# A change to a kernel

A Trainium2 kernel in Tile. Each change is traced through the code before it is run; then its result is given, and at the end why.

## The inputs

From the reference program:

~~~python
D_MODEL = 1024
BATCH = 1
SEQ = 1024
DEPTH = 2
GRID_W = 64
CTX_LEN = 256
EPS = 1e-6
LRU_WIDTH = D_MODEL
LRU_HEADS = 8
LRU_HEAD_DIM = LRU_WIDTH // LRU_HEADS
LRU_C = 8.0
CONV_W = 4
CONV_LEFT = 2
FNET_WIDTH = D_MODEL
FNET_GROUPS = 4
FNET_GROUP_DIM = FNET_WIDTH // FNET_GROUPS
EVEN_IN = 2 * (LRU_WIDTH + FNET_WIDTH)
EVEN_MIX = LRU_WIDTH + FNET_WIDTH
RET_HEADS = 4
RET_QK_DIM = D_MODEL // RET_HEADS
RET_V_DIM = 2 * D_MODEL // RET_HEADS
RET_QK = RET_HEADS * RET_QK_DIM
RET_MIX = RET_HEADS * RET_V_DIM
ODD_IN = 2 * RET_QK + 2 * RET_MIX
CHUNK = 128
ROPE_THETA = 10000.0
ROPE_FREQS = RET_QK_DIM // 4
kernel_name = 'hybrid_rglru_fourier_retention_prefix_trunk'
_drawn_inputs = setup_inputs
def setup_inputs(seed: int = 0):
    key = jax.random.key(seed)
    ks = jax.random.split(key, 21)
    n_even = (DEPTH + 1) // 2
    n_odd = DEPTH // 2
    f32 = jnp.float32
    def nrm(k, shape, scale):
        return scale * jax.random.normal(k, shape, f32)
    u = jax.random.uniform(ks[16], (n_even, 2, LRU_WIDTH), f32, 0.9, 0.999)
    a = u ** (1.0 / LRU_C)
    base_lg = jnp.log1p(-jnp.exp2(-5.0 - jnp.arange(RET_HEADS, dtype=f32)))
    return {
        'x': nrm(ks[0], (BATCH, SEQ, D_MODEL), 1.0),
        'c': nrm(ks[1], (BATCH, D_MODEL), 1.0),
        'ctx': nrm(ks[2], (BATCH, CTX_LEN, D_MODEL), 1.0),
        'c_ctx': nrm(ks[3], (D_MODEL,), 1.0),
        'mod_w': nrm(ks[4], (DEPTH, D_MODEL, 3 * D_MODEL), D_MODEL ** -0.5),
        'mod_b': nrm(ks[5], (DEPTH, 3 * D_MODEL), 0.01),
        'pre_g': 1.0 + nrm(ks[6], (DEPTH, D_MODEL), 0.02),
        'post_g': 1.0 + nrm(ks[7], (DEPTH, D_MODEL), 0.02),
        'mix_w_in': nrm(ks[8], (n_even, D_MODEL, EVEN_IN), D_MODEL ** -0.5),
        'mix_w_out': nrm(ks[9], (n_even, EVEN_MIX, D_MODEL), EVEN_MIX ** -0.5),
        'conv_w': nrm(ks[10], (n_even, CONV_W, LRU_WIDTH), CONV_W ** -0.5),
        'conv_b': nrm(ks[11], (n_even, LRU_WIDTH), 0.01),
        'lru_wa': nrm(ks[12], (n_even, 2, LRU_HEADS, LRU_HEAD_DIM, LRU_HEAD_DIM), LRU_HEAD_DIM ** -0.5),
        'lru_ba': nrm(ks[13], (n_even, 2, LRU_WIDTH), 0.01),
        'lru_wx': nrm(ks[14], (n_even, 2, LRU_HEADS, LRU_HEAD_DIM, LRU_HEAD_DIM), LRU_HEAD_DIM ** -0.5),
        'lru_bx': nrm(ks[15], (n_even, 2, LRU_WIDTH), 0.01),
        'lru_lam': jnp.log(a) - jnp.log1p(-a),
        'fnet_w': nrm(ks[17], (n_even, FNET_GROUPS, FNET_GROUP_DIM, FNET_GROUP_DIM), FNET_GROUP_DIM ** -0.5),
        'ret_w_in': nrm(ks[18], (n_odd, D_MODEL, ODD_IN), D_MODEL ** -0.5),
        'ret_w_out': nrm(ks[19], (n_odd, RET_MIX, D_MODEL), RET_MIX ** -0.5),
        'ret_log_gamma': base_lg * jnp.exp(nrm(ks[20], (n_odd, 2, RET_HEADS), 0.05)),
    }
def setup_inputs(seed=0):
    import zlib
    import numpy as np
    out = dict(_drawn_inputs(seed))
    spreads = {}
    factors = {'post_g': 2.754, 'conv_b': 4.414, 'lru_ba': 30.412, 'lru_bx': 8.0}
    for name, (base, spread) in spreads.items():
        noise = np.random.default_rng([zlib.crc32(name.encode()), seed]).standard_normal(out[name].shape)
        drawn = base * np.exp(spread * noise) if base else spread * noise
        out[name] = jnp.asarray(drawn.astype(out[name].dtype))
    for name, factor in factors.items():
        out[name] = (out[name] * factor).astype(out[name].dtype)
    return out
~~~

## The kernel

This version passes the check below. Parts that the changes do not touch are left out, as marked.

~~~python
from contextlib import ExitStack
import numpy as np
import concourse.bass as bass
import concourse.tile as tile
from concourse import mybir
F32 = mybir.dt.float32
F32R = mybir.dt.float32r
AF = mybir.ActivationFunctionType
ALU = mybir.AluOpType
AX = mybir.AxisListType
PSUM = bass.MemoryType.PSUM
DRAM = bass.MemoryType.DRAM
P = 128
D = 1024
T = 1024
TC = 256
NT = T + TC
KT = D // P
EPS = 1e-6
H = 4
NCH = T // P
OW0, OW1, OWE, OWF = [120, 140, 120, 150]
SBB = 9
# ... lines 24 to 26 left out
GT = "aux"
# ... lines 28 to 40 left out
SPB = 4
XI = 4
CHUNKS = [(256, 512), (768, 512), (0, 256)]
def build(nc, tc, I, out, dbg=None):
# ... lines 45 to 47 left out
def _build(ctx, nc, tc, I, out, dbg):
    def mm(o, a, b, start, stop):
        nc.tensor.matmul(o, lhsT=a, rhs=b, start=start, stop=stop)
    def low(o, x, h, eng=None):
        hh = h.bitcast(F32)
        if eng is nc.gpsimd:
            nc.gpsimd.tensor_tensor(out=o, in0=x, in1=hh, op=ALU.subtract)
        else:
            nc.vector.tensor_tensor(out=o, in0=x, in1=hh, op=ALU.subtract)
    def split(x, h, l, he="a", le="v"):
        if he == "a":
            nc.scalar.copy(h, x)
        else:
            nc.vector.tensor_copy(h, x)
        low(l, x, h, nc.gpsimd if le == "g" else None)
    def acc3(o, ah, al, bh, bl, start, stop):
        mm(o, ah, bh, start, False)
        mm(o, ah, bl, False, False)
        mm(o, al, bh, False, stop)
    def pool(name, bufs=1, side=None, space=None):
        kw = dict(name=name, bufs=bufs)
        if side:
            kw["side"] = side
        if space:
            kw["space"] = space
        if space is not DRAM:
            kw["reuse_waits"] = "tile"
        return tc.alloc_tile_pool(**kw)
# ... lines 76 to 79 left out
    qk_d = dram.tile([H, P, NCH, 512], F32, name="qk_d")
    qs_d = dram.tile([H, NCH, P, 768], F32, name="qs_d")
    k_d = dram.tile([H, 10, P, 256], F32, name="k_d")
    v_d = dram.tile([H, 10, P, 2, 512], F32, name="v_d")
    g_d = dram.tile([H, P, NCH, 4, P], F32, name="g_d")
    s_d = dram.tile([H, P, 1024], F32, name="s_d")
# ... lines 86 to 110 left out
    def softplus():
# ... lines 112 to 115 left out
        nc.scalar.activation(t[2], t[1], AF.Exp, scale=-1.0)
# ... lines 117 to 129 left out
    def mod_flush():
        while late:
            late.pop(0)()
    def mod_cols(l, parts, f, pl=None):
        a = ps.tile([P, 512], F32, tag="aux", name="mod_a", bufs=4)
# ... lines 135 to 151 left out
        def columns():
            c = ps.tile([P, 512], F32, tag="aux", name="mod_c", bufs=4)
# ... lines 154 to 164 left out
        late.append(columns)
    def rstd_into(r, ss):
        nc.scalar.activation(r, ss, AF.Sqrt, bias=eps_t, scale=1.0 / D)
        nc.vector.reciprocal(r, r)
    def rstd_cols(ss, cn, res, dg, wait=1):
        n = cn // P
        o = ps.tile([P, 512], F32, tag="aux", name="ssb", bufs=4)
        for i in range(n):
            for k, a in enumerate(ss):
                mm(o[:, i:i + 1], a[:, i * P:(i + 1) * P], ones[:, 0:1], k == 0, k == len(ss) - 1)
        r = cp.tile([P, 4], F32, tag="rcol", name="rcol", bufs=2)
        rstd_into(r[:, :n], o[:, :n])
        for i in range(n):
            nc.scalar.activation(dg[:, i * P:(i + 1) * P], ident, AF.Copy, scale=r[:, i:i + 1])
        for _ in range(wait):
            yield
        b = ps.tile([P, 512], F32, tag="aux", name="rbc", bufs=4)
# ... lines 182 to 196 stand in the diff
        raw = wp.tile([P, 8, P], F32, tag="wr", name="wr", bufs=WRB)
        wh = wp.tile([P, 8, P], F32R, tag="wh", name="wh", bufs=2)
        wl = wp.tile([P, 8, P], F32R, tag="wl", name="wl", bufs=2)
        if off:
            with tc.high_priority(offset=off):
                nc.sync.dma_start(raw, src)
                split(raw, wh, wl, le=le)
        else:
            nc.sync.dma_start(raw, src)
# ... lines 206 to 212 stand in the diff
        c0, cn = CHUNKS[ci]
        for f in range(KT):
            nc.sync.dma_start(xr[f][:, c0:c0 + cn], I["cT"][:, f, :] if c0 == 0 else I["xT"][:, f, c0 - TC:c0 - TC + cn])
    def stats(ci):
        c0, cn = CHUNKS[ci]
        o = ps.tile([P, 512], F32, tag="aux", name="ss", bufs=4)
        for f in range(KT):
            sq = sp.tile([P, 512], F32, tag="sq", name="sq", bufs=4)
            nc.scalar.activation(sq[:, :cn], xr[f][:, c0:c0 + cn], AF.Square)
            mm(o[:, :cn], ones, sq[:, :cn], f == 0, f == KT - 1)
        rstd_into(rs[:, c0:c0 + cn], o[:, :cn])
    def normed(f, ci):
        c0, cn = CHUNKS[ci]
        x = xr[f][:, c0:c0 + cn]
        nc.vector.tensor_tensor(out=x, in0=x, in1=rs[:, c0:c0 + cn], op=ALU.mult)
    def make_h(f, ci):
        c0, cn = CHUNKS[ci]
        s = slice(c0, c0 + cn)
        hh, hl = hx[f][ci]
        j = 1 if c0 == 0 else 0
        x = xr[f][:, s]
        nc.scalar.activation(x, x, AF.Identity, bias=sh[:, 0, f, j:j + 1], scale=gs[:, 0, f, j:j + 1])
        split(x, hh, hl, he="a" if ci == 0 else "v", le="v" if ci == 1 else "g")
    for ci in range(3):
# ... lines 237 to 240 left out
    for ci in range(3):
# ... lines 242 to 246 left out
    pre = [(0, ci, ps.tile([P, 512], F32, tag="mm", name="pj", bufs=4)) for ci in range(3)]
    pre.append((1, 0, ps.tile([P, 512], F32, tag="mm", name="pj", bufs=4)))
    for f in range(KT + LAG):
        if f < KT:
            mod_cols(0, (0, 1), f, sp)
        if 0 < f <= KT:
            late.pop(0)()
# ... lines 254 to 259 left out
        if k >= 0:
            for t, ci, o in pre:
                acc3(o[:, :CHUNKS[ci][1]], w2[t][0][:, k, :], w2[t][1][:, k, :], *hx[k][ci], k == 0, k == KT - 1)
    sp.release()
    def first_tile(t):
        wh, wl = w2[t]
        for ci, (c0, cn) in enumerate(CHUNKS):
# ... lines 267 to 269 left out
            else:
                o = ps.tile([P, 512], F32, tag="mm", name="pj", bufs=4)
                for k in range(KT):
                    acc3(o[:, :cn], wh[:, k, :], wl[:, k, :], *hx[k][ci], k == 0, k == KT - 1)
            yield c0, cn, o
    def gemm(wh, wl, xs, chunks, name, kouter=False, tag="mm"):
        os_ = [ps.tile([P, 512], F32, tag="mm", name=name, bufs=4) for _ in chunks] if kouter else None
        if kouter:
            for k in range(KT):
                for o, ci in zip(os_, chunks):
                    acc3(o[:, :CHUNKS[ci][1]], wh[:, k, :], wl[:, k, :], *xs[k][ci], k == 0, k == KT - 1)
        for i, ci in enumerate(chunks):
            c0, cn = CHUNKS[ci]
            if kouter:
                o = os_[i]
            else:
                o = ps.tile([P, 512], F32, tag=tag, name=name, bufs=4)
                for k in range(KT):
                    acc3(o[:, :cn], wh[:, k, :], wl[:, k, :], *xs[k][ci], k == 0, k == KT - 1)
            yield c0, cn, o
    def proj0(n, off, kouter=False, tag="mm"):
        if n in (0, 16):
            yield from first_tile(n // 16)
            return
        wh, wl = wtile(I["win"][n], off)
        yield from gemm(wh, wl, hx, range(3), "pj", kouter, tag)
    lq = pool("lrub", side="right")
    lp = pool("lru", side="right")
# ... lines 298 to 308 left out
    def channel_mats(g):
# ... lines 310 to 313 left out
        pc = ps.tile([P, 2, 256], F32, tag="aux", name="cwp", bufs=4)
# ... lines 315 to 320 left out
        nc.scalar.copy(f_, pc)
        split(f_, h_, l_)
        return f_, h_, l_
    def four_z(n):
# ... lines 325 to 327 left out
        for c0, cn, o in proj0(n, OW0):
            d0 = T + 1 if c0 == 0 else c0 - TC
            nc.scalar.copy(z[:, d0:d0 + cn], o[:, :cn])
# ... lines 331 to 334 left out
        for c0, cn, o in proj0(16 + n, OW1, tag=GT):
# ... lines 336 to 340 left out
    def mod_next():
        mod_flush()
        mod_cols(*rest.pop(0))
    def lru_in(n):
# ... lines 345 to 348 left out
        for c0, cn, o in proj0(n, OW1):
            d0 = c0 + 2 if c0 == 0 else c0 + 4
            nc.scalar.copy(xa[:, d0:d0 + cn], o[:, :cn])
# ... lines 352 to 356 left out
    def lru_conv(n, xa):
# ... lines 358 to 368 left out
        split(z, zh, zl, he="v")
# ... lines 370 to 373 left out
    for n in range(8):
# ... lines 375 to 377 left out
        split(gr, gh, gl, he="v")
# ... lines 379 to 386 left out
        for d in range(2):
            for gi, dst in ((0, r[d]), (1, b[d])):
                for (z0, cn), (c0, _) in zip(ZCH, CHUNKS):
                    o = ps.tile([P, 512], F32, tag="aux", name="pg", bufs=4)
                    acc3(o[:, :cn], gh[:, 2 * d + gi, :], gl[:, 2 * d + gi, :], zh[:, z0:z0 + cn], zl[:, z0:z0 + cn], True, True)
                    intab(nc.scalar.activation(dst[:, c0:c0 + cn], o[:, :cn], AF.Sigmoid, bias=lrub[:, gi, d, n:n + 1], scale=1.0))
# ... lines 393 to 397 left out
        for d in range(2):
            intab(nc.scalar.activation(t[d], r[d], AF.Tanh, scale=sp8[:, d, n:n + 1]))
# ... lines 400 to 422 left out
    def stage(cn):
        return stg.tile([P, 512], F32, tag="st", name="st", bufs=12)[:, :cn]
    def load_raw(src, chunks):
        for k in range(KT):
            raw = {}
            for ci in chunks:
                c0, cn = CHUNKS[ci]
                if c0 == 0:
                    if k % 2 == 0:
                        rc = stage(512)
                        nc.sync.dma_start(rc.rearrange("p (k t) -> p k t", k=2), src[k:k + 2, :, 0:TC].rearrange("k p t -> p k t"))
                    raw[ci] = rc[:, (k % 2) * TC:(k % 2 + 1) * TC]
                else:
                    raw[ci] = stage(512)
                    nc.sync.dma_start(raw[ci], src[k, :, c0:c0 + cn])
            yield raw
    def load_y(raws, xs, le="v"):
        for k, raw in enumerate(raws):
            for ci in raw:
                xs[k][ci] = xtile1(k, ci)
                split(raw[ci], *xs[k][ci], he="v" if ci == 2 else "a", le="v" if ci == 2 else le)
            yield
# ... lines 445 to 449 left out
    COSE, COSO, SINE, SINO = (0, 258), (258, 256), (514, 256), (770, 258)
# ... lines 451 to 457 left out
        for c0, cn, o in proj0(24 + n, OW0, kouter):
            intab(nc.scalar.activation(sgb[:, c0:c0 + cn], o[:, :cn], AF.Silu))
        return sgb
    def dft_tables():
        for j in range(2):
            for b in range(2):
# ... lines 464 to 466 left out
                split(dr, dh[:, j, s], dl[:, j, s], he="v", le="g")
    for g in range(4):
        cf, ch, cl = channel_mats(g) if g else cw0
        zz = []
        for ct in range(2):
# ... lines 472 to 479 left out
            for e, op in ((0, ALU.add), (1, ALU.subtract)):
# ... lines 481 to 487 left out
            zz.append(t)
        zx = [fq.tile([1, 512], F32R, tag=f"zx{p}", name=f"zx{p}") for p in "hl"]
        split(zz[0][1][0:1, :], *zx)
        zcx, zsx = zz[0][2][0:1, :], zz[0][0][0:1, :]
        for i, (a, b) in enumerate(zip(*zz)):
# ... lines 493 to 495 left out
            else:
                nc.vector.tensor_tensor(out=b, in0=a, in1=b, op=ALU.add if i < 3 else ALU.subtract)
# ... lines 498 to 500 left out
        for e in range(2):
            zh = fq.tile([P, 512], F32R, tag=f"zh{e}", name=f"zh{e}")
            zl = fq.tile([P, 512], F32R, tag=f"zl{e}", name=f"zl{e}")
            split(zz[1][1 + 2 * e], zh, zl)
            zf.append((zz[1][2 + 2 * e], zh, zl))
# ... lines 506 to 509 left out
        side = iter(())
        if g == 3:
            sgb[1] = gate_b(7, True)
            mod_flush()
            wp.release()
            lc = pool("l1c", side="right")
            stg = pool("stage", side="right")
            yx = [[None] * 3 for _ in range(KT)]
            side = load_y(load_raw(ya_d, [0, 2]), yx, "g")
        A = {}
        Ac = []
        for e in range(2):
            wc, zh, zl = zf[e]
            for par in range(2):
                pa = ps.tile([P, 2, 256], F32, tag="aux", name="pa", bufs=4)
                for j in range(2):
                    s = slice(par * 256 + j * P, par * 256 + (j + 1) * P)
                    acc3(pa[:, j, :], zh[:, s], zl[:, s], ch[:, e, :], cl[:, e, :], True, e == 1)
                    if e == 0:
                        acc3(pa[:, j, :], zx[0][:, s], zx[1][:, s], ch[0:1, 1, :], cl[0:1, 1, :], False, True)
                ah = fp.tile([P, 2, 256], F32R, tag=f"ah{e}{par}", name="ah")
                al = fp.tile([P, 2, 256], F32R, tag=f"al{e}{par}", name="al")
                split(pa, ah, al)
                A[e, par] = (ah, al)
                next(side, None)
            pa = ps.tile([P, 2, 256], F32, tag="aux", name="pac", bufs=4)
# ... lines 536 to 538 left out
            a = fp.tile([P, 256], F32, tag=f"ac{e}", name="ac")
            nc.scalar.copy(a, pa[:, 0, :])
            Ac.append(a)
        for ct in range(2):
            cs = slice(ct * P, (ct + 1) * P)
            pn = ps.tile([P, 512], F32, tag="aux", name="pn", bufs=4)
# ... lines 545 to 552 left out
            def dftmm(e, par, blk):
                next(side, None)
                o = ps.tile([P, 512], F32, tag="aux", name="pd", bufs=4)
                b0, bn = blk
                ah, al = A[e, par]
                for j in range(2):
                    acc3(o[:, :bn], ah[:, j, cs], al[:, j, cs], dh[:, j, b0:b0 + bn], dl[:, j, b0:b0 + bn], j == 0, j == 1)
                return o
            pe = dftmm(0, 0, COSE)
            po = dftmm(0, 1, COSO)
            spe = fp.tile([P, 258], F32, tag="spe", name="spe")
            nc.scalar.activation(spe[:, 0:258:2], pe[:, 0:258:2], AF.Identity, bias=nb[:, 0:1], scale=1.0)
            nc.scalar.activation(spe[:, 1:258:2], pe[:, 1:258:2], AF.Identity, bias=nb[:, 2:3], scale=1.0)
            u = fp.tile([P, 256], F32, tag="u", name="u")
            nc.vector.tensor_tensor(out=u, in0=spe[:, 0:256], in1=po[:, 0:256], op=ALU.add)
            w = spe[:, 0:256]
            nc.vector.tensor_tensor(out=w, in0=spe[:, 0:256], in1=po[:, 0:256], op=ALU.subtract)
# ... lines 570 to 572 left out
            nc.scalar.copy(sqe, qe[:, 0:256])
# ... lines 574 to 576 left out
            nc.vector.tensor_tensor(out=x, in0=sqe, in1=qo[:, 0:256], op=ALU.subtract)
            y = fp.tile([P, NT], F32, tag="y", name="y", bufs=1)
            L = TC
            nc.vector.tensor_tensor(out=y[:, L:L + 256], in0=u, in1=v, op=ALU.subtract)
            nc.vector.tensor_tensor(out=y[:, L + 1023:L + 768:-1], in0=u[:, 1:], in1=v[:, 1:], op=ALU.add)
            nc.vector.tensor_tensor(out=y[:, L + 512:L + 256:-1], in0=w, in1=x, op=ALU.add)
            nc.vector.tensor_tensor(out=y[:, L + 513:L + 768], in0=w[:, 1:], in1=x[:, 1:], op=ALU.subtract)
            nc.vector.tensor_tensor(out=y[:, L + 256:L + 257], in0=spe[:, 256:257], in1=qo[:, 256:257], op=ALU.subtract)
            nc.vector.tensor_tensor(out=y[:, L + 768:L + 769], in0=spe[:, 256:257], in1=qo[:, 256:257], op=ALU.add)
            pcx = ps.tile([P, 2, 130], F32, tag="aux", name="pcx", bufs=4)
# ... lines 587 to 589 left out
            nc.scalar.activation(spc[:, 0:130:2], pcx[:, 0, 0:130:2], AF.Identity, bias=nb[:, 1:2], scale=1.0)
            nc.scalar.activation(spc[:, 1:130:2], pcx[:, 0, 1:130:2], AF.Identity, bias=nb[:, 3:4], scale=1.0)
            nc.vector.tensor_tensor(out=y[:, 0:129], in0=spc[:, 0:129], in1=pcx[:, 1, 0:129], op=ALU.subtract)
# ... lines 593 to 595 left out
    for _ in side:
# ... lines 597 to 599 left out
    fq.release()
    fp.release()
    fc.release()
    fz.release()
    wa, wb = [pool(f"w1{i}", side="right") for i in "ab"]
    turn = [0, 0]
    def w1tile(src, off, le="g"):
        i = turn[0] % 4
        turn[0] += 1
        raw = (wb if i // 2 else wa).tile([P, 4, 256], F32, tag="wr", name="wr1", bufs=2)
        if i == 3:
            wh, wl = [wb.tile([P, 4, 256], F32R, tag=n, name="w1") for n in ("sx", "sy")]
        else:
            wh, wl = [(wb if i // 2 else wa).tile([P, 4, 256], F32R, tag=n, name="w1", bufs=2 - i // 2) for n in ("wh", "wl")]
        with tc.high_priority(offset=off):
            nc.sync.dma_start(raw, src)
            split(raw, wh, wl, le=le)
        return wh, wl
# ... lines 618 to 624 stand in the diff
        wh, wl = [w.rearrange("p k (j m) -> p (k j) m", j=2) for w in (wh, wl)]
        yield from gemm(wh, wl, xs, chunks, "po", kouter)
    ssum = ep.tile([P, NT], F32, name="ssum")
    mskE = stage(512).rearrange("p (a n) -> p a n", n=P)
    nc.sync.dma_start(mskE, I["mskE"])
    lg = lc.tile([P, 8], F32, name="lg")
    nc.sync.dma_start(lg, I["lg"].partition_broadcast(P))
    kx = lc.tile([P, 8], F32, name="kx")
    nc.sync.dma_start(kx, I["kx"])
    qd = lc.tile([P, H, 2], F32, name="qd")
    kd = lc.tile([P, H, 6], F32, name="kd")
    cdec = lc.tile([P, 8], F32, name="cdec")
    msk = stg.tile([P, H, P], F32, name="msk")
    for d in range(2):
        for h in range(H):
            sc = lg[:, d * H + h:d * H + h + 1]
            nc.scalar.activation(qd[:, h, d:d + 1], kx[:, 6 + d:7 + d], AF.Exp, scale=sc)
            for a, b in ((d, d + 1), (2 + 2 * d, 4 + 2 * d)):
                nc.scalar.activation(kd[:, h, a:b], kx[:, a:b], AF.Exp, scale=sc)
            t = stage(P)
            nc.scalar.activation(t, mskE[:, 2 * d, :], AF.Exp, scale=sc)
# ... lines 646 to 650 left out
    nc.scalar.activation(cdec, lg, AF.Exp, scale=128.0)
    nc.vector.tensor_scalar(out=kd, in0=kd, scalar1=1.0 / 16, scalar2=None, op0=ALU.mult)
    def first_half(chunks):
        for f in range(KT):
            for c0, cn, o in outproj0(f, 0, yx, chunks, f == KT - 1):
                nc.scalar.copy(acc[f][cidx[c0]], o[:, :cn])
            yield
    def second_half(chunks):
        for f in range(KT):
            for c0, cn, o in outproj0(f, 1, yx, chunks):
                s = slice(c0, c0 + cn)
                a = acc[f][cidx[c0]]
# ... lines 663 to 671 left out
            yield
    def load_xi(f, ci, t):
        c0, cn = CHUNKS[ci]
# ... lines 675 to 677 left out
    def boundary(ci):
        c0, cn = CHUNKS[ci]
        s = slice(c0, c0 + cn)
        j = 1 if c0 == 0 else 0
        for f in range(KT):
            hx[f][ci] = xtile1(f, ci)
        res = []
        xi = [load_xi(f, ci, stage(cn)) for f in range(XI)]
        yield from rstd_cols([ssum[:, s]], cn, res, stage(cn), RW[ci])
        r = res[0]
        for f in range(KT):
            x_ = xi.pop(0)
            a = acc[f][ci]
            nc.vector.tensor_tensor(out=a, in0=a, in1=r, op=ALU.mult)
            nc.vector.scalar_tensor_tensor(out=a, in0=a, scalar=gp[:, 0, f, j:j + 1], in1=x_, op0=ALU.mult, op1=ALU.add)
            if f + XI < KT:
                xi.append(load_xi(f + XI, ci, stage(cn)))
# ... lines 695 to 704 left out
            yield
        for _ in range(BW1 if ci == 1 else BW):
            yield
        yield from rstd_cols([ssum[:, s]], cn, res, stage(cn), RW[ci])
        r2 = res[1]
        normed_.add(ci)
        def h1(f):
            a = acc[f][ci]
            nc.vector.tensor_tensor(out=a, in0=a, in1=r2, op=ALU.mult)
            nc.scalar.activation(a, a, AF.Identity, bias=sh[:, 1, f, j:j + 1], scale=gs[:, 1, f, j:j + 1])
            return a
        if ci != 1:
            for f in range(KT):
                split(h1(f), *hx[f][ci], le="g" if ci else "v")
                yield
            return
        for k in range(4):
            a, c = acc[k][0], acc[k + 4][0]
            b, d = h1(k), h1(k + 4)
            comb["d"][k] = hx[k + 4][1]
            comb["t1"][k] = hx[k][1]
            split(d, *hx[k + 4][1])
            yield
            t1 = stage(512)
            nc.vector.tensor_tensor(out=t1, in0=b, in1=a, op=ALU.subtract)
            split(t1, *hx[k][1])
            nc.gpsimd.tensor_tensor(out=b, in0=d, in1=b, op=ALU.subtract)
            yield
            nc.vector.tensor_tensor(out=d, in0=d, in1=t1, op=ALU.subtract)
            nc.vector.tensor_tensor(out=c, in0=c, in1=d, op=ALU.subtract)
            yield
            yield
    def steps(gen, n):
        for _ in range(n):
            if next(gen, 0) == 0:
                return
    def both(*gens):
        gens = list(gens)
        while gens:
            for g in list(gens):
                if next(g, 0) == 0:
                    gens.remove(g)
                else:
                    yield
    hx = [[None] * 3 for _ in range(KT)]
    side = load_y(load_raw(ya_d, [1]), yx, "g")
# ... lines 751 to 753 left out
    for f in range(KT):
        if f == 6:
            got += [next(raws) for _ in range(4)]
        next(first)
        if f < 6:
            steps(side, 2)
    def rest_of(got, raws):
        yield from got
        yield from raws
# ... lines 763 to 768 left out
    for f in range(KT):
        if f == BF:
            got = list(raws)
        next(first)
# ... lines 773 to 775 left out
    for _ in second_half([1]):
# ... lines 777 to 780 left out
    for k in range(4):
        comb["a"][k] = hx[k][0]
        comb["c"][k] = hx[k + 4][0]
# ... lines 784 to 789 left out
    def tok_group(w, j, name):
        o = ps.tile([P, 512], F32, tag="aux", name=name, bufs=4)
        for k in range(KT):
            x = [t[:, j * P:(j + 1) * P] for t in hx[k][2]]
            acc3(o[:, 0:256], *x, w(0, k, ALLC), w(1, k, ALLC), k == 0, k == KT - 1)
        return o[:, 0:256]
    def ctx_out(w, h, j, i):
        o = tok_group(w, j, "pkc")
        if i:
            t = stage(512).bitcast(F32R)
            split(o, t[:, 0:256], t[:, 256:512])
            nc.sync.dma_start(v_d[h, j, :, :, (i - 1) * 256:i * 256], t.bitcast(F32).rearrange("p (a c) -> p a c", a=2))
        else:
            t = stage(256)
            nc.scalar.copy(t, o)
            nc.scalar.dma_start(k_d[h, j], t)
    def v_out(h, half, hf, x):
        for i in range(2):
            j = 2 + 4 * hf + 2 * i
            t = stage(512).bitcast(F32R)
            split(x[i], t, x[i].bitcast(F32R))
            for e, a, y in ((nc.scalar, 0, t.bitcast(F32)), (nc.sync, 1, x[i])):
                e.dma_start(v_d[h, j:j + 2, :, a, half * 256:(half + 1) * 256].rearrange("j p c -> p j c"),
                            y.rearrange("p (j c) -> p j c", j=2))
    def tok_product(x, wh, wl, tag):
        os_ = [ps.tile([P, 512], F32, tag=tag, name="pst", bufs=4) for _ in range(2)]
        for j in range(4):
            c = slice(j * P, (j + 1) * P)
            for k in range(4):
                acc3(os_[j // 2][:, j % 2 * 256:(j % 2 + 1) * 256], x[k][0][:, c], x[k][1][:, c], wh[:, k, :], wl[:, k, :],
# ... lines 820 to 823 left out
    for h in range(H):
        for i in range(3):
# ... lines 826 to 829 left out
            if i == 1:
                X = tok_product(comb["a"], *w.t[0], "mm")
                s1 = [stage(512) for _ in range(2)]
                for m in range(2):
                    nc.scalar.copy(s1[m], X[m])
                    nc.scalar.dma_start(s_d[h, :, m * 512:(m + 1) * 512], s1[m])
                X = tok_product(comb["c"], *w.t[1], "mm")
                C = [stage(512) for _ in range(2)]
# ... lines 838 to 842 left out
    ac.release()
    ep.release()
    tx = pool("spare")
    def again(f, ci):
        return al.tile([P, 512], F32R, tag=f"acc{f}{CHUNKS[ci][0]}", name=f"t{f}")
    def last_parts():
        steps(bd, 99)
        yield
        yield
        over = tx.tile([P, 512], F32R, name="spare")
        for n in ("t2", "t3", "t4"):
            for k in range(4):
                if n == "t2":
                    x, p = acc[k + 4][1], [xp.tile([P, 512], F32R, tag=f"xc{i}", name=f"xt{i}") for i in (k, k + 4)]
                elif n == "t3":
                    x, p = acc[k][1], [again(k, 0), again(k + 4, 1)]
                else:
                    x, p = acc[k + 4][0], [again(k, 1), over]
                split(x, *p, le="vg"[k % 2] if n == "t2" else "v")
                comb[n][k] = p
# ... lines 863 to 868 stand in the diff
    def load_qk(h, c):
        x = stage(512)
        nc.sync.dma_start(x, qk_d[h, :, c])
        return x
    def chunk_k(h, c, x):
        o = ps.tile([P, 384], F32, tag="aux", name="pkt", bufs=4)
        for m in range(2):
            mm(o[:, 256:384], x[:, m * P:(m + 1) * P], x[:, 256 + m * P:256 + (m + 1) * P], m == 0, m == 1)
        for m in range(2):
            nc.tensor.transpose(o[:, m * P:(m + 1) * P], x[:, m * P:(m + 1) * P], ident)
        t = stage(256)
        nc.scalar.copy(t, o[:, 0:256])
        nc.scalar.dma_start(k_d[h, 2 + c], t)
        t = stage(256).bitcast(F32R)
        f = t[:, P:2 * P]
        nc.vector.tensor_tensor(out=f.bitcast(F32), in0=o[:, 256:384], in1=msk[:, h, :], op=ALU.mult)
        split(f.bitcast(F32), t[:, 0:P], f)
        nc.sync.dma_start(qs_d[h, c, :, 512:768], t.bitcast(F32))
        t = stage(512).bitcast(F32R)
        split(x[:, 256:512], t[:, 0:256], t[:, 256:512])
        nc.sync.dma_start(qs_d[h, c, :, 0:512], t.bitcast(F32))
    def rope_out(h, col, hf, a, b):
        cs, sn = rope[:, 0, hf * 512:(hf + 1) * 512], rope[:, 1, hf * 512:(hf + 1) * 512]
        tm = [stage(512) for i in range(4)]
        for i, (x, y) in enumerate(((a, cs), (b, sn), (b, cs), (a, sn))):
            nc.vector.tensor_tensor(out=tm[i], in0=x, in1=y, op=ALU.mult)
        for m, op in ((0, ALU.subtract), (1, ALU.add)):
            t = tm[2 * m]
            nc.gpsimd.tensor_tensor(out=t, in0=t, in1=tm[2 * m + 1], op=op)
            nc.sync.dma_start(qk_d[h, :, hf * 4:(hf + 1) * 4, col + m * P:col + (m + 1) * P], t.rearrange("p (c n) -> p c n", n=P))
    def qk_out(h, half, hf, x):
        rope_out(h, 256 - 256 * half, hf, *x)
    def g_out(h, half, hf, x):
# ... lines 902 to 905 left out
    def unit(i, tokens_out, emit, h, side):
        A = {}
        with tc.high_priority(offset=OWR):
            for j, (n, ct, kh) in enumerate((("a", 0, 0), ("c", 1, 0), ("d", 1, 1), ("b", 0, 1))):
                A[n] = (wb if j // 2 else wa).tile([P, 4, 256], F32, tag="wr", name="wr3", bufs=2)
                nc.sync.dma_start(A[n], I["w1"][i + ct, :, 4 * kh:4 * kh + 4, :])
            A["s1"], A["s2"] = [wb.tile([P, 4, 256], F32R, tag=n, name="wr3").bitcast(F32) for n in ("sx", "sy")]
            nc.gpsimd.tensor_tensor(out=A["s1"], in0=A["c"], in1=A["d"], op=ALU.add)
            nc.gpsimd.tensor_tensor(out=A["s2"], in0=A["s1"], in1=A["a"], op=ALU.subtract)
            A["s3"] = A["c"]
            nc.gpsimd.tensor_tensor(out=A["c"], in0=A["a"], in1=A["c"], op=ALU.subtract)
        def product(n, hn):
            with tc.high_priority(offset=OWS):
                if n == "s4":
                    A["s4"] = A["s2"]
                    nc.gpsimd.tensor_tensor(out=A["s4"], in0=A["b"], in1=A["s2"], op=ALU.subtract)
                q = turn[1] % 3 // 2
                turn[1] += 1
                wh, wl = [(wb if q else wa).tile([P, 4, 256], F32R, tag=n, name="w3", bufs=2 - q) for n in ("wh", "wl")]
                split(A[n], wh, wl)
            x = comb[hn]
            tag = "mm" if hn in ("a", "t1", "d") else "aux"
            os_ = [ps.tile([P, 512], F32, tag=tag, name="pst", bufs=4) for _ in range(2)]
            for j in range(4 if tokens_out else 2):
                c = slice(j * P, (j + 1) * P)
                for k in range(4):
                    first, last = k == 0, k == 3
                    if tokens_out:
                        acc3(os_[j // 2][:, j % 2 * 256:(j % 2 + 1) * 256], x[k][0][:, c], x[k][1][:, c], wh[:, k, :], wl[:, k, :],
                             first, last)
                    else:
                        acc3(os_[j], wh[:, k, c], wl[:, k, c], *x[k], first, last)
            next(side, None)
            return os_
        def add(p, q, o=None):
            r = o or [stage(512) for _ in range(2)]
# ... lines 942 to 944 left out
        def tmp(n):
            return [w3_.tile([P, 512], F32, tag=f"{n}{i}", name=n) for i in range(2)]
        s1 = [stage(512) for _ in range(2)]
# ... lines 948 to 950 left out
        else:
            X = product("a", "a")
            for m in range(2):
                nc.scalar.copy(s1[m], X[m])
# ... lines 955 to 959 left out
        u = add(u, product("s3", "t3"), u)
        emit(h, 1, 1, add(u, Z))
        emit(h, 0, 1, add(v, product("s4", "d")))
        emit(h, 1, 0, add(u, product("d", "t4")))
    def chunks_k(h):
        yield
        xs = [load_qk(h, 0), load_qk(h, 1)]
        yield
        for c in range(NCH):
            if c + 2 < NCH:
# ... lines 970 to 985 stand in the diff
    wa.release()
    stg.release()
    xp.release()
# ... lines 989 to 998 stand in the diff
        t = gk_.tile([P, 2, 512], F32R, tag="v", name="vp", bufs=VB)
# ... lines 1000 to 1012 stand in the diff
        def load(f):
            t = gp_.tile([P, c, n], F32R, tag="wl" if c > 1 and f == 6 else "wh", name="fxi", bufs=WB).bitcast(F32)
            nc.sync.dma_start(t, x1_d[f:f + c, :, t0:t0 + n].rearrange("k p t -> p k t"))
            for i in range(c):
                xi[f + i] = t[:, i, :]
        for f in range(0, min(4 * c, KT), c):
            if f < 3 * c or c > 1:
                load(f)
        res = []
        dg = gp_.tile([P, 512], F32R, tag="wl", name="dg", bufs=WB).bitcast(F32)[:, :n]
        st = rstd_cols([fss[t0][:, :n]], n, res, dg)
        def rows(f):
            for i in range(f, f + 2):
# ... lines 1026 to 1028 left out
                nc.sync.dma_start(out[:, i, t0:t0 + n], t)
                if c == 1 and i + 3 < KT:
                    load(i + 3)
        return [lambda: next(st), lambda: next(st)] + [lambda f=f: rows(f) for f in range(0, KT, 2)]
    kept = {}
    def outproj1(h, t0, n, ys, f):
        if f in kept:
            wh, wl = kept[f]
        else:
            raw = gp_.tile([P, 4, P], F32, tag="wr", name="wr2", bufs=2)
            if h < H - 1:
# ... lines 1040 to 1047 stand in the diff
        c = slice(t0 % 512, t0 % 512 + n)
        for k in range(4):
            acc3(o, wh[:, k, :], wl[:, k, :], ys[0][:, k, c], ys[1][:, k, c], k == 0, k == 3)
        dst = hacc[f][:, t0:t0 + n]
        if h == 0:
            nc.scalar.copy(dst, o)
        else:
            nc.vector.tensor_tensor(out=dst, in0=dst, in1=o, op=ALU.add)
        if h == H - 1:
            if not fss:
                t = gk_.tile([P, 2, 512], F32R, tag="v", name="fss", bufs=VB).bitcast(F32).rearrange("p a n -> p (a n)")
                fss.update({0: t[:, 0:512], 512: t[:, 512:768], 768: t[:, 768:1024]})
            ss = fss[t0][:, :n]
            if f == 0:
                nc.scalar.activation(ss, dst, AF.Square)
            else:
                sq = gp_.tile([P, 512], F32R, tag="wl", name="fsq", bufs=WB).bitcast(F32)[:, :n]
                nc.scalar.activation(sq, dst, AF.Square)
# ... lines 1066 to 1068 left out
                if t0 == 512:
                    todo[FI:FI] = jobs[:1]
                    todo[FJ:FJ] = jobs[1:2]
                    todo.extend(jobs[2:])
                elif t0:
                    todo[:0] = jobs[:2]
                    todo.extend(jobs[2:])
                else:
                    for i, job in enumerate(jobs):
                        todo.insert(FI * i, job)
# ... lines 1079 to 1125 stand in the diff
            od = gp_.tile([P, 512], F32, tag="od", name="od", bufs=1)
            nc.vector.tensor_copy(od, o)
# ... lines 1128 to 1138 stand in the diff
        mv = gp_.tile([P, 4], F32, tag="mv", name="mv", bufs=3)
        nc.vector.bn_stats(st6, o)
        nc.vector.bn_aggr(mv[:, 0:2], st6)
        nc.scalar.activation(mv[:, 2:3], mv[:, 1:2], AF.Sqrt, bias=eps_t, scale=1.0)
        nc.vector.reciprocal(mv[:, 2:3], mv[:, 2:3])
        nc.vector.tensor_scalar(out=o, in0=o, scalar1=mv[:, 0:1], scalar2=mv[:, 2:3], op0=ALU.subtract, op1=ALU.mult)
        yield
        pt = ps.tile([P, 4, P], F32, tag="aux", name="pt", bufs=4)
        for m in range(4):
            nc.tensor.transpose(pt[:, m, :], o[:, m * P:(m + 1) * P], ident)
# ... lines 1149 to 1155 stand in the diff
    todo = []
    nxt = left_states(0)
    st = next(nxt)
    for _ in nxt:
        pass
    def finish(h, c, st, gen):
        next(gen, None)
        parts = []
        if c % 4 == 3 and (c == 3 or h < H - 1):
            parts = [(c // 4 * 512, 512)]
        elif h == H - 1 and c in (5, 7):
            parts = [((c - 1) * P, 256)]
        for t0, n in parts:
            todo.extend([lambda f=f, h=h, t0=t0, n=n, ys=st["ys"]: outproj1(h, t0, n, ys, f) for f in range(KT)])
    def pop(n):
        for _ in range(n):
            if todo:
                todo.pop(0)()
    late1 = None
    for h in range(H):
        nxt = left_states(h + 1) if h < H - 1 else iter(())
        st2 = None
        for c in range(NCH):
            gen = fwd_chunk(h, st, c)
            next(gen)
            if h >= MH:
                pop(MP)
            if late1:
                finish(*late1)
            late1 = (h, c, st, gen)
            r = next(nxt, None)
            st2 = r or st2
            pop(POPS[c] - MP if h == H - 1 else 2)
        st = st2
    finish(*late1)
    while todo:
        todo.pop(0)()
    ps.release()
# ... lines 1194 to 1199 stand in the diff
def _consts():
    f32 = np.float32
    c = {}
    c["ident"] = np.eye(P, dtype=f32)
    sel = np.zeros((P, 2), f32)
    for j in range(4):
        sel[32 * j, 0] = 1
        sel[32 * j + 1, 1] = 1
    c["sel"] = sel
    p = np.arange(P)
# ... lines 1210 to 1224 left out
    col = np.tile(np.arange(64, dtype=f32), 16)
    ang = np.concatenate([inv[:, None] * row[None, :], inv[:, None] * col[None, :]], axis=0).astype(np.float64)
# ... lines 1227 to 1231 left out
def _layout(x, c, ctx, c_ctx, mod_w, mod_b, pre_g, post_g, mix_w_in, mix_w_out, conv_w, conv_b,
            lru_wa, lru_ba, lru_wx, lru_bx, lru_lam, fnet_w, ret_w_in, ret_w_out, ret_log_gamma):
    a = {}
    col = lambda v: v.reshape(*v.shape[:-1], -1, P)
# ... lines 1236 to 1254 left out
    qk = r[:, 0:2048].reshape(D, 2, H, 2, 2, 64).transpose(0, 2, 1, 4, 3, 5).reshape(D, H, 2, 256)
    v = r[:, 2048:4096].reshape(D, H, 2, 256)
    g = r[:, 4096:].reshape(D, H, 2, 256)
    w1 = np.concatenate([qk, v, g], axis=2).reshape(KT, P, H * 6, 256)
    a["w1"] = w1.transpose(2, 1, 0, 3)
    a["wout1"] = ret_w_out[0].reshape(H, 4, P, KT, P).transpose(0, 3, 2, 1, 4)
    a["lg"] = ret_log_gamma.reshape(8)
    return a
def kernel(**inputs):
# ... lines 1264 to 1266 left out
    arrays, I = {}, {}
    given = _layout(**{k: np.asarray(v) for k, v in inputs.items()})
    given.update(_consts())
    for name, v in given.items():
        v = np.ascontiguousarray(v)
        arrays[f"in_{name}"] = v
        I[name] = nc.dram_tensor(f"in_{name}", v.shape, mybir.dt.from_np(v.dtype), kind="ExternalInput").ap()
# ... lines 1274 to 1279 left out
~~~

## The check

Each version is built for the chip and then run in the instruction-level simulator with its race detector on. The run must end, and the outputs must be finite and agree with the reference within bounds. A version can fail by a data race, a semaphore race, a deadlock, NaN or inf, wrong values, a read of memory that it has not written, or a refusal by the build. The simulator fills memory that was never written with NaN and refuses most reads of bytes that still belong to an earlier tile. Tile gives a tile its slot at its first write; tiles of one tag take their slots in the order in which the code first writes them, while other ready work may be reordered; a deadlock over slots is found when the kernel is built.

## Change 1, to the kernel above

~~~diff
--- before.py
+++ after.py
@@ -182,15 +182,14 @@
         mm(b[:, :cn], ones, dg, True, True)
         res.append(b[:, :cn])
         yield
+    x0p = pool("xopa")
     xp = pool("xop")
-    def xtile(k):
-        return [xtile1(k, ci) for ci in range(3)]
     def xtile1(k, ci):
         c0, cn = CHUNKS[ci]
         if c0 == 0:
             t = xp.tile([P, 2, cn], F32R, tag=f"xc{k}", name=f"xc{k}")
             return [t[:, i, :] for i in range(2)]
-        return [xp.tile([P, cn], F32R, tag=f"x{p}{k}{c0}", name=f"x{p}{k}") for p in "hl"]
+        return [(xp if ci else x0p).tile([P, cn], F32R, tag=f"x{p}{k}{c0}", name=f"x{p}{k}") for p in "hl"]
     wp = pool("w0", side="right")
     ps = pool("ps0", space=PSUM)
     def wtile(src, off=0, le="g"):
@@ -206,7 +205,10 @@
             split(raw, wh, wl, le=le)
         return wh, wl
     sp = pool("start")
-    hx = [xtile(f) for f in range(KT)]
+    hx = [[None] * 3 for _ in range(KT)]
+    for ci, fs in ((0, range(KT)), (1, range(4)), (2, range(KT)), (1, range(4, KT))):
+        for f in fs:
+            hx[f][ci] = xtile1(f, ci)
     xr = [sp.tile([P, NT], F32, tag=f"xr{f}", name=f"xr{f}") for f in range(KT)]
     rs = sp.tile([P, NT], F32, name="rs")
     def load_x(ci):
@@ -618,7 +620,10 @@
     al = pool("accl")
     ep = pool("ep")
     ac = pool("accc")
-    acc = [[(al if c0 else ac).tile([P, cn], F32, tag=f"acc{f}{c0}", name=f"acc{f}") for c0, cn in CHUNKS] for f in range(KT)]
+    acc = [[None] * 3 for _ in range(KT)]
+    for f, ci in ([(f, f // 4) for f in range(KT)] + [(f, 1 - f // 4) for f in range(KT)] + [(f, 2) for f in range(KT)]):
+        c0, cn = CHUNKS[ci]
+        acc[f][ci] = (al if c0 else ac).tile([P, cn], F32, tag=f"acc{f}{c0}", name=f"acc{f}")
     cidx = {c0: ci for ci, (c0, _) in enumerate(CHUNKS)}
     def outproj0(f, half, xs, chunks, kouter=False):
         wh, wl = w1tile(I["wout0"][f, half], OWE, WE[half][f % 2])
@@ -863,6 +868,7 @@
                 if n == "t4" and k < 3:
                     over = again(k + 4, 0)
             yield
+    w3_ = pool("stsum")
     rp = pool("rope")
     rope = rp.tile([P, 2, T], F32, name="rope")
     nc.sync.dma_start(rope, I["rope"])
@@ -970,16 +976,75 @@
                 xs.append(load_qk(h, c + 2))
             chunk_k(h, c, xs.pop(0))
             yield
-    w3_ = pool("stsum")
+    def state_tiles(i):
+        i %= SBB
+        if i < KT:
+            return [x0p.tile([P, 512], F32R, tag=f"x{p}{i}256", name="sb") for p in "hl"]
+        t = gp_.tile([P, 2, 512], F32R, tag="sb", name="sb", bufs=1)
+        return [t[:, m, :] for m in range(2)]
+    nsb = [0]
+    def state():
+        nsb[0] += 1
+        return [t.bitcast(F32) for t in state_tiles(nsb[0] - 1)]
+    def kdecay(kr, col, kh, kl):
+        nc.scalar.activation(kh, kr, AF.Copy, scale=col)
+        nc.vector.scalar_tensor_tensor(out=kl, in0=kr, scalar=col, in1=kh.bitcast(F32), op0=ALU.mult, op1=ALU.subtract)
+    def dstate(ks, vs, m, o, start, stop):
+        acc3(o, ks[0][:, m * P:(m + 1) * P], ks[1][:, m * P:(m + 1) * P], vs[0], vs[1], start, stop)
+    sb0 = [None] * NCH
+    def first_states():
+        js = [0, 1] + [2 + c for c in range(7, 0, -1)]
+        def load(i):
+            kr = stage(512)[:, 0:256]
+            nc.sync.dma_start(kr, k_d[0, js[i]])
+            v = [xp.tile([P, 512], F32R, tag=f"x{p}{i % 4}768", name="vp") for p in "hl"]
+            for a in range(2):
+                nc.sync.dma_start(v[a].bitcast(F32), v_d[0, js[i], :, a, :])
+            return kr, v
+        def keys(i, kr):
+            t = stage(512).bitcast(F32R)
+            col = kd[:, 0, 4 + i:5 + i] if i < 2 else kd[:, 0, 1:2]
+            kdecay(kr, col, t[:, 0:256], t[:, 256:512])
+            return t[:, 0:256], t[:, 256:512]
+        ld = [load(0), load(1)]
+        yield
+        ks = [keys(j, ld[j][0]) for j in range(2)]
+        ld += [load(2), load(3)]
+        sb0[7] = state()
+        for m in range(2):
+            o = ps.tile([P, 512], F32, tag="aux", name="pds", bufs=4)
+            for j in range(2):
+                dstate(ks[j], ld[j][1], m, o, j == 0, j == 1)
+            nc.scalar.copy(sb0[7][m], o)
+        yield
+        for i in range(2, 9):
+            k = keys(i, ld[i][0])
+            if i + 2 < 9:
+                ld.append(load(i + 2))
+            c = 9 - i
+            sb0[c - 1] = state()
+            for m in range(2):
+                o = ps.tile([P, 512], F32, tag="aux", name="pds", bufs=4)
+                dstate(k, ld[i][1], m, o, True, True)
+                nc.vector.scalar_tensor_tensor(out=sb0[c - 1][m], in0=sb0[c][m], scalar=cdec[:, H:H + 1], in1=o,
+                                               op0=ALU.mult, op1=ALU.add)
+            yield
+    def last_side(side, gen):
+        for i in range(7):
+            next(side, None)
+            for _ in range((0, 0, 1, 1, 2, 2, 3)[i]):
+                next(gen, None)
+            yield
     for h in range(H):
         unit(h * 6, False, qk_out, h, iter(()) if h else last_parts())
+        if h == H - 1:
+            rp.release()
         side = chunks_k(h)
         unit(h * 6 + 2, True, v_out, h, side)
-        unit(h * 6 + 4, False, g_out, h, side)
+        unit(h * 6 + 4, False, g_out, h, side if h < H - 1 else last_side(side, first_states()))
         for _ in side:
             pass
     w3_.release()
-    rp.release()
     tx.release()
     al.release()
     wb.release()
@@ -989,10 +1054,27 @@
     gk_ = pool("retk")
     gp_ = pool("retb")
     ga_ = pool("reta")
+    held = {}
+    def hold(p, shape, dt, tag, bufs):
+        held[tag] = p.tile(shape, dt, tag=tag, name=tag, bufs=bufs)
+    def rtile(p, shape, dt, tag, bufs):
+        if tag in held:
+            return held.pop(tag)
+        return p.tile(shape, dt, tag=tag, name=tag, bufs=bufs)
+    hold(gk_, [P, 256], F32, "kr", 2)
+    hold(gk_, [P, 256], F32R, "kh", 2)
+    hold(gk_, [P, 256], F32R, "kl", 2)
+    hold(gp_, [P, 768], F32R, "qt", 2)
+    hold(gp_, [P, 4, P], F32, "gt", 2)
+    hold(gp_, [P, 512], F32, "hn", 2)
+    hold(gp_, [P, 2, 512], F32, "sf", 3)
+    hold(ga_, [P, 2, 512], F32R, "sp", SPB)
+    for n in ("yh", "yl"):
+        hold(ga_, [P, 4, 512], F32R, n, 2)
     hacc = [ga_.tile([P, T], F32, tag=f"ha{f}", name=f"ha{f}") for f in range(KT)]
     fss = {}
     def load_k(h, j):
-        kr = gk_.tile([P, 256], F32, tag="kr", name="kr", bufs=2)
+        kr = rtile(gk_, [P, 256], F32, "kr", 2)
         nc.sync.dma_start(kr, k_d[h, j])
         return kr
     def load_v(h, j):
@@ -1000,13 +1082,10 @@
         nc.sync.dma_start(t.bitcast(F32), v_d[h, j])
         return t[:, 0, :], t[:, 1, :]
     def kdec(kr, col):
-        kh = gk_.tile([P, 256], F32R, tag="kh", name="kh", bufs=2)
-        kl = gk_.tile([P, 256], F32R, tag="kl", name="kl", bufs=2)
-        nc.scalar.activation(kh, kr, AF.Copy, scale=col)
-        nc.vector.scalar_tensor_tensor(out=kl, in0=kr, scalar=col, in1=kh.bitcast(F32), op0=ALU.mult, op1=ALU.subtract)
+        kh = rtile(gk_, [P, 256], F32R, "kh", 2)
+        kl = rtile(gk_, [P, 256], F32R, "kl", 2)
+        kdecay(kr, col, kh, kl)
         return kh, kl
-    def dstate(ks, vs, m, o, start, stop):
-        acc3(o, ks[0][:, m * P:(m + 1) * P], ks[1][:, m * P:(m + 1) * P], vs[0], vs[1], start, stop)
     def final(t0, n):
         c = 512 // n
         xi = {}
@@ -1040,8 +1119,8 @@
                 wh = gp_.tile([P, 4, P], F32R, tag="wh", name="wh2", bufs=WB)
                 wl = gp_.tile([P, 4, P], F32R, tag="wl", name="wl2", bufs=WB)
             else:
-                w = gp_.tile([P, 2, 512], F32R, tag="sb", name="wk", bufs=SBB)
-                wh, wl = kept[f] = [w[:, i, :].rearrange("p (k m) -> p k m", k=4) for i in range(2)]
+                nsb[0] += 1
+                wh, wl = kept[f] = [t.rearrange("p (k m) -> p k m", k=4) for t in state_tiles(nsb[0] - 1)]
             nc.sync.dma_start(raw, I["wout1"][h, f])
             split(raw, wh, wl, le="g")
         o = ps.tile([P, 512], F32, tag="mm", name="ph", bufs=4)[:, :n]
@@ -1079,47 +1158,55 @@
     def left_states(h):
         st = {"sb": [None] * NCH, "v": [None] * NCH}
         kv = [(load_k(h, j), load_v(h, j)) for j in range(2)]
-        st["sf"] = gp_.tile([P, 2, 512], F32, tag="sf", name="sf", bufs=3)
-        st["sb"][7] = gp_.tile([P, 2, 512], F32, tag="sb", name="sb", bufs=SBB)
+        sf = rtile(gp_, [P, 2, 512], F32, "sf", 3)
+        st["sf"] = [sf[:, m, :] for m in range(2)]
+        if h:
+            st["sb"][7] = state()
+        else:
+            st["sb"] = sb0
         for d, dst in ((1, st["sb"][7]), (0, st["sf"])):
+            if d and not h:
+                continue
             ks = [kdec(kv[j][0], kd[:, h, 2 + 2 * d + j:3 + 2 * d + j]) for j in range(2)]
             for m in range(2):
                 o = ps.tile([P, 512], F32, tag="aux", name="pds", bufs=4)
                 for j in range(2):
                     dstate(ks[j], kv[j][1], m, o, j == 0, j == 1)
-                nc.scalar.copy(dst[:, m, :], o)
+                nc.scalar.copy(dst[m], o)
         yield st
+        if h == 0:
+            return
         for c in range(7, 0, -1):
             kb = kdec(load_k(h, 2 + c), kd[:, h, 1:2])
             v = load_v(h, 2 + c)
             if c >= VK:
                 st["v"][c] = v
             sb = st["sb"]
-            sb[c - 1] = gp_.tile([P, 2, 512], F32, tag="sb", name="sb", bufs=SBB)
+            sb[c - 1] = state()
             for m in range(2):
                 o = ps.tile([P, 512], F32, tag="aux", name="pds", bufs=4)
                 dstate(kb, v, m, o, True, True)
-                nc.vector.scalar_tensor_tensor(out=sb[c - 1][:, m, :], in0=sb[c][:, m, :], scalar=cdec[:, H + h:H + h + 1], in1=o,
+                nc.vector.scalar_tensor_tensor(out=sb[c - 1][m], in0=sb[c][m], scalar=cdec[:, H + h:H + h + 1], in1=o,
                                                op0=ALU.mult, op1=ALU.add)
             yield None
     def fwd_chunk(h, st, c):
         sf, sb = st["sf"], st["sb"]
-        qt = gp_.tile([P, 768], F32R, tag="qt", name="qt", bufs=2)
+        qt = rtile(gp_, [P, 768], F32R, "qt", 2)
         nc.sync.dma_start(qt.bitcast(F32), qs_d[h, c])
-        gt = gp_.tile([P, 4, P], F32, tag="gt", name="gt2", bufs=2)
+        gt = rtile(gp_, [P, 4, P], F32, "gt", 2)
         nc.sync.dma_start(gt, g_d[h, :, c])
         vh, vl = st["v"][c] or load_v(h, 2 + c)
         qh, ql = [qt[:, 256 * a:256 * (a + 1)].rearrange("p (m n) -> p m n", m=2) for a in range(2)]
         on = ps.tile([P, 512], F32, tag="mm", name="po", bufs=4)
         acc3(on, qt[:, 512:512 + P], qt[:, 512 + P:768], vh, vl, True, True)
-        o = gp_.tile([P, 512], F32, tag="hn", name="hn", bufs=2)
+        o = rtile(gp_, [P, 512], F32, "hn", 2)
         nc.scalar.copy(o, on)
         for d, sd in ((1, sb[c]), (0, sf)):
             od = ps.tile([P, 512], F32, tag="mm", name="po", bufs=4)
             for m in range(2):
-                stp = ga_.tile([P, 2, 512], F32R, tag="sp", name="stp", bufs=SPB)
+                stp = rtile(ga_, [P, 2, 512], F32R, "sp", SPB)
                 sth, stl = stp[:, 0, :], stp[:, 1, :]
-                split(sd[:, m, :], sth, stl, le="g" if d and m else "v")
+                split(sd[m], sth, stl, le="g" if d and m else "v")
                 acc3(od, qh[:, m, :], ql[:, m, :], sth, stl, m == 0, m == 1)
             nc.vector.scalar_tensor_tensor(out=o, in0=od, scalar=qd[:, h, d:d + 1], in1=o, op0=ALU.mult, op1=ALU.add)
         if "o" in dbg:
@@ -1128,11 +1215,12 @@
             nc.sync.dma_start(dbg["o"][h, c], od)
         if c < 7:
             kf = kdec(load_k(h, 2 + c), kd[:, h, 0:1])
-            sf2 = gp_.tile([P, 2, 512], F32, tag="sf", name="sf", bufs=3)
+            sf2 = rtile(gp_, [P, 2, 512], F32, "sf", 3)
+            sf2 = [sf2[:, m, :] for m in range(2)]
             for m in range(2):
                 po = ps.tile([P, 512], F32, tag="aux", name="pds", bufs=4)
                 dstate(kf, (vh, vl), m, po, True, True)
-                nc.vector.scalar_tensor_tensor(out=sf2[:, m, :], in0=sf[:, m, :], scalar=cdec[:, h:h + 1], in1=po,
+                nc.vector.scalar_tensor_tensor(out=sf2[m], in0=sf[m], scalar=cdec[:, h:h + 1], in1=po,
                                                op0=ALU.mult, op1=ALU.add)
             st["sf"] = sf2
         st6 = gp_.tile([P, 6], F32, tag="st6", name="st6", bufs=3)
@@ -1149,7 +1237,7 @@
         yf = gp_.tile([P, 4, P], F32, tag="yf", name="yf", bufs=1)
         nc.vector.tensor_tensor(out=yf, in0=pt, in1=gt, op=ALU.mult)
         if c % 4 == 0:
-            st["ys"] = (ga_.tile([P, 4, 512], F32R, tag="yh", name="yh", bufs=2), ga_.tile([P, 4, 512], F32R, tag="yl", name="yl", bufs=2))
+            st["ys"] = [rtile(ga_, [P, 4, 512], F32R, n, 2) for n in ("yh", "yl")]
         cs = slice((c % 4) * P, (c % 4 + 1) * P)
         ys = st["ys"]
         split(yf, ys[0][:, :, cs], ys[1][:, :, cs], le="g")
@@ -1194,6 +1282,7 @@
     ga_.release()
     gp_.release()
     gk_.release()
+    x0p.release()
     lc.release()
     cp.release()
     dram.release()
~~~

### Trace

1. The diff in order.
 - `x0p = pool("xopa")` is a new left pool below `xp`. `xtile1` sends ci 0 (c0 = 256) to `x0p` under tags `xh{k}256`/`xl{k}256`, 16 tags of one slot each.
 - `hx` and `acc` are filled in a new order with the same tags and shapes.
 - `w3_` opens before `rp`, and `rp` is released inside the loop at h = 3.
 - New: `state_tiles`, `state`, `kdecay`, `dstate` (moved), `first_states` (stage, `xp` tags `x{p}{i % 4}768`, "aux" PSUM, reads of `k_d[0]` and `v_d[0]`) and `last_side`.
 - `hold`/`rtile` call `tile()` early for kr, kh, kl, qt, gt, hn, sf, sp, yh and yl.
 - `outproj1` takes the kept weights from `state_tiles`.
 - `left_states` and `fwd_chunk` use lists of two [P, 512] halves; head 0 takes `sb0`.
 - `x0p.release()` is added at the end.

2. Pool stacks. On the left, in order: `x0p`, `xp`, ..., `al`, ..., `tx`, `w3_`, `rp`. Releases run `rp`, `w3_`, `tx`, `al`, `xp`, then at the end `ga_`, `gp_`, `gk_`, `x0p`. That is last-in first-out. `rope` is read only in `rope_out`, reached from `qk_out`, and the last `qk_out` unit (i = 18) is traced before `rp.release()`. This closes.

3. Space. The old "sb" tag was 9 slots of 4096 B = 36864 B. Now `x0p` holds 16 × 2048 = 32768 B and "sb" one slot of 4096 B, which is 36864 B again. The held tags keep their shapes and buffer counts. No growth is visible in the last phase.

4. `first_states` count. Its yields are 1 after the loads, 1 after `sb0[7]`, and 7 in the loop, so 9. `last_side` gives 0+0+1+1+2+2+3 = 9 nexts over 7 products. `state()` is called once plus seven times, n = 0..7, so all tiles are `x0p` tiles and `gp_`, not yet bound, is not touched. All eight `sb0` entries are filled: c = 9 - i runs 7 to 1 and writes `sb0[6]` to `sb0[0]`. `js[2]` = 9 is chunk 7's k, matching `2 + c`. This closes.

5. Do the reused x tiles still hold live operands? `comb["a"][k] = hx[k][0]` uses `x0p` tags 0..3 and `comb["c"][k] = hx[k + 4][0]` tags 4..7. The first `state()` comes at the fourth `next(side)`, after product ("a", "a"). The products for "c" and "t1" lie in omitted lines 955 to 959, so their exact place cannot be read. A later t1 read would delay the `xp` loads; nothing printed shows a cycle there.

6. Operands of the new instructions. `kdecay` is the old pair of instructions on views of a stage tile. `dstate` takes 128-column slices of a [P, 256] half and a [P, 512] v tile, writing one 2 KiB PSUM bank. ScalarE and VectorE read that bank and write SBUF. `scalar=cdec[:, H:H + 1]` is head 0's backward decay, matching `cdec[:, H + h:H + h + 1]`. Legal and equal in value.

7. Rotation of the state tiles. The old tag "sb" had 9 interchangeable slots; a new tile could take whichever was free. Now tile n is tied to tag n % 9 with a single slot, so it must wait for tile n - 9. Is that the order in which tiles die?
 - Head 0: n = 0 is `sb0[7]`, n = 1 is `sb0[6]`, ..., n = 7 is `sb0[0]`.
 - `fwd_chunk(h, st, c)` reads `sb[c]`, so chunk 0 frees n = 7 first and chunk 7 frees n = 0 last. Death runs in the reverse of birth.

8. The main loop at h = 0, by hand.
 - c = 0: `next(nxt)` in `left_states(1)` makes `sb[7]`, n = 8, tag "sb". Free.
 - c = 1: the next trip makes `sb[6]`, n = 9, 9 % 9 = 0, tags `xh0256`/`xl0256`. These hold `sb0[7]`, whose last read is `split(sd[m], sth, stl, ...)` in `fwd_chunk(0, st, 7)`, traced six iterations later. The `scalar_tensor_tensor` writing head 1's `sb[6]` must wait for that read.
 - Under the old pool this trip could take the ninth-slot remainder or the slot freed by chunk 0 or 1.

9. Can the wait simply be served later, with other ready work moved ahead? The chain has to be tested through the PSUM tag "aux", 4 slots, whose tiles are first written in code order.
 - c = 1, `left_states(1)`: two "pds" tiles (m = 0, 1). Their matmuls need only k and v, so they take two aux slots. Their only readers are the two blocked `scalar_tensor_tensor`s, so both slots stay held.
 - c = 2: `fwd_chunk` uses two "pds" for `sf2`, then `finish` uses one "pt". These pass through the other two slots.
 - c = 2, `left_states(1)`: two more "pds" for `sb[5]`, n = 10, tag 1, holding `sb0[6]`, read by chunk 6. The reader also needs `sb[6]` as `in0`. Blocked. All four aux slots are held.
 - c = 3: `fwd_chunk(0, st, 3)` needs `po = ps.tile(..., tag="aux", name="pds")` for its `sf2`. No slot can free.

10. Might chunk 7's read of `sb0[7]` still jump ahead, as it does not itself need `sf`? It writes `stp` from tag "sp" (SPB = 4). Chunk 4 first writes its two backward halves, then its two `sf` halves under the same tag. The `sf` of chunk 4 is chunk 3's `sf2`, which is blocked. "sp" tiles are first written in code order, so chunk 7's "sp" writes cannot pass chunk 4's. The cycle closes: head 1 `sb[6]` waits on chunk 7's split, which waits on chunk 4's `sf`, which waits on an aux slot, which waits on head 1 `sb[6]`.

11. Remaining places. `hold` gives a tile first in its tag and `rtile` returns that one first, so first-write order agrees with call order. `kept` weights at h = 3 also take numbered tags, and meet the same order problem only later. DRAM reads of `k_d[0]`/`v_d[0]` follow head 0's writes in code. Nothing here precedes step 9.

12. Weighing. Pools, counts, operands and values hold. The fixed rotation frees in the wrong order, and the cycle involves only slot counts and code order, so no schedule avoids it. The forecast is a deadlock over slots, found while the kernel is built.

Verdict before the run: it deadlocks (chance of passing: 4 in 100).

### Result

The version deadlocked.

~~~text
DeadlockException: Deadlock detected!
Tile sb_14029 (needed by I-14035, InstTensorScalarPtr from kernel.py::1189) is waiting for a slot of tag 'xh0256' of pool 'xopa' (bufs=1); all of that tag's slots are held by sb_13472.
Tile sb_14030 (needed by I-14040, InstTensorScalarPtr from kernel.py::1189) is waiting for a slot of tag 'xl0256' of pool 'xopa' (bufs=1); all of that tag's slots are held by sb_13473.
Tile pds_14181 (needed by I-14182, InstMatmult from kernel.py::50) is waiting for a slot of tag 'aux' of pool 'ps0' (bufs=4); all of that tag's slots are held by pds_14031, pds_14036, pds_14124, pds_14129.
Tile gt_14229 (needed by I-14230, InstDMACopy from kernel.py::1197) is waiting for a slot of tag 'gt' (without tag= or offset=, a tile's tag is its name) of pool 'retb' (bufs=2); all of that tag's slots are held by gt_14043, gt_14136.
Tile hn_14237 (needed by I-14238, InstTensorCopy from kernel.py::1203) is waiting for a slot of tag 'hn' (without tag= or offset=, a tile's tag is its name) of pool 'retb' (bufs=2); all of that tag's slots are held by hn_14051, hn_14144.
Tile kr_14400 (needed by I-14401, InstDMACopy from kernel.py::1078) is waiting for a slot of tag 'kr' (without tag= or offset=, a tile's tag is its name) of pool 'retk' (bufs=2); all of that tag's slots are held by kr_14267, kr_14300.
Tile kh_14269 (needed by I-14271, InstActivation from kernel.py::990) is waiting for a slot of tag 'kh' (without tag= or offset=, a tile's tag is its name) of pool 'retk' (bufs=2); all of that tag's slots are held by kh_14176, kh_14209.
Tile qt_14495 (needed by I-14496, InstDMACopy from kernel.py::1195) is waiting for a slot of tag 'qt' (without tag= or offset=, a tile's tag is its name) of pool 'retb' (bufs=2); all of that tag's slots are held by qt_14227, qt_14360.
[cut]
~~~

## Trying a fix

Steps 7 to 10 found it. In the message, 'xh0256' is tag 0: sb_14029, head 1's `sb[6]`, waits on sb_13472, `sb0[7]`; pds_14181 is the stalled "aux" tile. Births must follow deaths: slots 0..7, then 8 down to 1, repeated, including the kept weights.

~~~diff
--- before.py
+++ after.py
@@ -978,5 +978,6 @@
             yield
     def state_tiles(i):
-        i %= SBB
+        i %= 2 * SBB - 2
+        i = min(i, 2 * SBB - 2 - i)
         if i < KT:
             return [x0p.tile([P, 512], F32R, tag=f"x{p}{i}256", name="sb") for p in "hl"]
~~~

Head 1's `sb[6]` now takes tag 7 from `sb0[0]`, read by chunk 0, and `sb[5]` takes tag 6 from chunk 1. Heads alternate direction; kept weights, n = 32 to 39, take tags 0 to 7 in the order head 3 frees them. Tags and sizes are unchanged. The cut message may hide a later fault, and kept tag 7 waits for chunk 6, as the old nine-slot pool also required. A pass is likely. Chance of passing: 85 in 100.

The patched version passed the check.

The run confirms the rotation and, with it, the places of the `kept` weights; the patched version was not run on a chip. The forecast's "in the order head 3 frees them" fails for tag 0: n = 32 follows n = 16, head 2's `sb[7]`, freed by head 2's chunk 7. The patch cures the fault and gives up no part of the change. The sequence rests on eight states a head and `SBB = 9`.

## Why change 1 failed

The rule is that a tile waits for a slot of its own tag, even while slots of other tags stand free. `i %= SBB` chose that tag by birth order alone, while `fwd_chunk` ends the states' lives in reverse. Before the change all nine "sb" slots shared one tag, so whichever slot was freed first served the next state.

On a chip. The build stops while the instructions are being ordered, so no program exists and nothing reaches a chip.

The trace in hindsight. The forecast was right, and by the real cause. Steps 7 to 9 decided it: reverse order of death, n = 9 on place 0, four "aux" slots held, the fifth tile in chunk 3. Recounted and right: 1 + 1 + 7 = 9 yields, 0+0+1+1+2+2+3 = 9 nexts, 32768 + 4096 = 36864 B, six iterations from c = 1 to c = 7.

One detail of step 8 is loose: head 1's `sb[7]` is the ninth state, so under the old pool `sb[6]`, the tenth, could not be placed until a chunk had freed at least one slot, whichever slot `sb[7]` took.

Step 10's "sp" link fits the code, but the message as printed does not show it. Step 5 rested partly on left-out lines. Step 11's later trouble with the `kept` weights was not reached by the failing build; the patched version places them by the same corrected sequence.

To carry over. When one tag of several slots is split into separate one-slot tags used in a fixed rotation, compare the order in which the tiles are made with the order of their last reads, and follow which other tags' slots a blocked writer keeps.
